# A change to a kernel

A Trainium2 kernel in Tile. Each change is traced through the code before it is run; then its result is given, and at the end why.

## The inputs

From the reference program:

~~~python
D_MODEL = 1024
BATCH = 1
SEQ = 1024
DEPTH = 1
HEAD_DIM = 64
RWKV_HEADS = 8
RWKV_WIDTH = RWKV_HEADS * HEAD_DIM
ATT_HEADS = 8
ATT_WIDTH = ATT_HEADS * HEAD_DIM
IDX_HEADS = 8
IDX_DIM = 64
DECAY_RANK = 64
AAA_RANK = 64
GATE_RANK = 128
MAX_TOPK = 256
Q_BLOCK = 128
ROPE_THETA = 10000.0
D_FF = ((8 * D_MODEL // 3 + 255) // 256) * 256
NORM_EPS = 1e-6
LNX_EPS = 64e-5
RWKV_COLS = 3 * RWKV_WIDTH + DECAY_RANK + AAA_RANK + GATE_RANK
ATT_COLS = 3 * ATT_WIDTH
IDX_COLS = IDX_HEADS * IDX_DIM + IDX_DIM + IDX_HEADS
GATE_COLS = 2 * D_MODEL
IN_COLS = RWKV_COLS + ATT_COLS + IDX_COLS + GATE_COLS
kernel_name = "hybrid_rwkv7_dsa_gated_block"
_drawn_inputs = setup_inputs
def setup_inputs(seed: int = 0) -> dict:
    key = jax.random.key(seed)
    ks = jax.random.split(key, 24)
    nrm = lambda k, shape, s: jax.random.normal(k, shape, jnp.float32) * s
    return {
        "x": jax.random.normal(ks[0], (BATCH, SEQ, D_MODEL), jnp.float32),
        "norm1_g": 1.0 + nrm(ks[1], (D_MODEL,), 0.05),
        "w_in": nrm(ks[2], (D_MODEL, IN_COLS), D_MODEL ** -0.5),
        "tshift_mu": jax.random.uniform(ks[3], (RWKV_COLS,), jnp.float32),
        "w_decay_up": nrm(ks[4], (DECAY_RANK, RWKV_WIDTH), 0.5 * DECAY_RANK ** -0.5),
        "w0": nrm(ks[5], (RWKV_WIDTH,), 0.5),
        "a_up": nrm(ks[6], (AAA_RANK, RWKV_WIDTH), 0.5 * AAA_RANK ** -0.5),
        "a0": nrm(ks[7], (RWKV_WIDTH,), 0.5),
        "g_up": nrm(ks[8], (GATE_RANK, RWKV_WIDTH), GATE_RANK ** -0.5),
        "k_k": 0.85 + nrm(ks[9], (RWKV_WIDTH,), 0.05),
        "k_a": 1.0 + nrm(ks[10], (RWKV_WIDTH,), 0.05),
        "r_k": nrm(ks[11], (RWKV_HEADS, HEAD_DIM), 0.1),
        "lnx_g": 1.0 + nrm(ks[12], (RWKV_WIDTH,), 0.05),
        "lnx_b": nrm(ks[13], (RWKV_WIDTH,), 0.01),
        "w_o_rwkv": nrm(ks[14], (RWKV_WIDTH, D_MODEL), RWKV_WIDTH ** -0.5),
        "w_o_att": nrm(ks[15], (ATT_WIDTH, D_MODEL), ATT_WIDTH ** -0.5),
        "w_out": nrm(ks[16], (D_MODEL, D_MODEL), D_MODEL ** -0.5),
        "norm2_g": 1.0 + nrm(ks[17], (D_MODEL,), 0.05),
        "w_ffn_in": nrm(ks[18], (D_MODEL, 2 * D_FF), D_MODEL ** -0.5),
        "w_ffn_out": nrm(ks[19], (D_FF, D_MODEL), D_FF ** -0.5),
        "normf_g": 1.0 + nrm(ks[20], (D_MODEL,), 0.05),
    }
def setup_inputs(seed=0):
    import zlib
    import numpy as np
    out = dict(_drawn_inputs(seed))
    spreads = {}
    factors = {'w_decay_up': 2.862, 'k_k': 50.771, 'k_a': 2.728, 'lnx_g': 3.531, 'lnx_b': 25.071}
    for name, (base, spread) in spreads.items():
        noise = np.random.default_rng([zlib.crc32(name.encode()), seed]).standard_normal(out[name].shape)
        drawn = base * np.exp(spread * noise) if base else spread * noise
        out[name] = __import__('jax').numpy.asarray(drawn.astype(out[name].dtype))
    for name, factor in factors.items():
        out[name] = (out[name] * factor).astype(out[name].dtype)
    return out
~~~

## The kernel

This version passes the check below. Parts that the changes do not touch are left out, as marked.

~~~python
import math
from collections import deque
from contextlib import ExitStack, nullcontext
import numpy as np
import concourse.bass as bass
import concourse.tile as tile
from concourse import mybir
from concourse._compat import with_exitstack
F32 = mybir.dt.float32
F32R = mybir.dt.float32r
BF16 = mybir.dt.bfloat16
I32 = mybir.dt.int32
# ... lines 13 to 20 left out
HT = 512
NFF = 22
GROUPS = [(0, 8), (8, 8), (16, 6)]
BLOCKED = range(3, 16)
HB = HT // 2
# ... lines 26 to 38 left out
def block_kernel(ctx: ExitStack, tc: tile.TileContext, ins: dict, outT: bass.AP, outR: bass.AP, stop=None, dbg=None):
    nc = tc.nc
    V, A, G, T, SY = nc.vector, nc.scalar, nc.gpsimd, nc.tensor, nc.sync
    cp = ctx.enter_context(tc.tile_pool(name="cp", bufs=1))
    wp = ctx.enter_context(tc.tile_pool(name="wp", bufs=2))
    tp = ctx.enter_context(tc.tile_pool(name="tp", bufs=4))
    dp = ctx.enter_context(tc.tile_pool(name="dp", bufs=1, space=bass.MemoryType.DRAM))
# ... lines 46 to 52 left out
    G.dma_start(kc, ins["consts"][:, 0:2, :])
# ... lines 54 to 62 left out
    widx = cp.tile([128, 8, 8], F32, name="widx")
    halo = cp.tile([128, 14], F32, name="halo")
    smp = ctx.enter_context(tc.tile_pool(name="smp", bufs=1, side="right"))
    smp.tile([128, 48], F32, name="edge")
    def scratch(name, shape):
        return [dp.tile(shape, F32, name=f"{name}{h}") for h in range(2)]
    d_rw = {ct: dp.tile([n, 128, S], F32, name=f"d_rw{ct}")
            for ct, n in ((CT_R, 4), (CT_K, 4), (CT_V, 4), (CT_WA, 1), (CT_GD, 1))}
    d_q = scratch("d_q", [2, 8, 64, HT])
    d_k = scratch("d_k", [4, 4, 64, HT])
    d_v = scratch("d_v", [4, 128, HT])
    d_iq = scratch("d_iq", [2, 8, 64, HT])
    d_ik = scratch("d_ik", [2, 64, HT])
    d_g = scratch("d_g", [16, 128, HT])
# ... lines 77 to 82 stand in the diff
    d_bs = [dp.tile([2, 4, 256], F32, name=f"d_bs{q}") for q in range(4)]
    d_n = [dp.tile([64, 32, 32], F32, name=f"d_n{q}") for q in range(4)]
    d_w = [dp.tile([64, 32, 32], F32, name=f"d_w{q}") for q in range(4)]
    def acc():
        return psA.tile([128, HT], F32, tag="acc", name="acc")
    def mix():
        return psM.tile([128, HT], F32, tag="mix", name="mix")
    def tmp():
        return tp.tile([128, HT], F32, tag="tmp", name="tmp")
    def split(hi, lo, x):
        A.activation(hi, x, AF.Copy)
        V.tensor_tensor(lo, x, hi.bitcast(F32), op=ALU.subtract)
    owed = []
    def pay():
        while owed:
            hi, lo, x = owed.pop()
            V.tensor_tensor(lo, x, hi.bitcast(F32), op=ALU.subtract)
    wq = [SY]
    def raw_weights(src, nk=8):
        st = wp.tile([128, nk, 128], F32, tag="wst", name="wst", bufs=3)
        wq[0].dma_start(st, src)
        return st
    def weights(src, nk=8, rush=True, st=None, pool=None):
        with tc.high_priority() if rush else nullcontext():
            if st is None:
                st = raw_weights(src, nk)
            hi, lo = ((pool or wp).tile([128, nk, 128], F32R, tag=tag, name=tag, bufs=8 if pool else None)
                      for tag in ("whi", "wlo"))
            split(hi, lo, st)
        return hi, lo
    def mm3(ps, w, act, nk=8, wk=0, ak=0, tok=None):
        whi, wlo = w
        ahi, alo = act
        tok = slice(0, HT) if tok is None else tok
# ... lines 117 to 125 left out
    def mm3_last(pss, ws, act, nk, tok=slice(0, HT), within=False):
# ... lines 127 to 146 left out
    def pump(n):
        credit[0] += n
        while credit[0] > 0 and fill:
            try:
                credit[0] -= abs(next(fill[0]))
            except StopIteration:
                fill.popleft()
        if not fill:
            credit[0] = 0
    beside, left = [None], [None]
    def ticks(n, m):
        for i in range(m):
            pump(n * (i + 1) // m - n * i // m)
            next(beside[0], None)
    def run(*gens):
        for g in gens:
            for _ in g:
                pass
    def run_over(gen):
        for n in gen:
            if n < 0:
                pump(-n)
    def blend(a, b, n, m):
        a, b = iter(a), iter(b)
        while a is not None or b is not None:
            for _ in range(n):
                if a is not None:
                    y = next(a, None)
# ... lines 175 to 178 left out
            for _ in range(m):
                if b is not None:
                    y = next(b, None)
# ... lines 182 to 185 left out
    def act_tiles(pool, tag, tags=None):
        hi, lo = ((tags or (f"{tag}hi", f"{tag}lo"))[i] for i in range(2))
        return (pool.tile([128, 8, HT], F32R, tag=hi, name=f"{tag}hi"),
                pool.tile([128, 8, HT], F32R, tag=lo, name=f"{tag}lo"))
    def opened(side, name, **kw):
        stack = ExitStack()
        return stack, stack.enter_context(tc.tile_pool(name=name, bufs=1, side=side, reuse_waits="tile", **kw))
    class Rms:
        def __init__(self, h, tok=slice(0, HT)):
# ... lines 195 to 204 left out
        def columns(self, rs2=None):
# ... lines 206 to 213 left out
            G.tensor_tensor(rs2[:, :n], rs[:, :n], mhalf[:, :n], op=ALU.pow)
# ... lines 215 to 226 left out
    def gsplit(hi, lo, x, gcol):
        g = par[:, gcol:gcol + 1]
        A.activation(hi, x, AF.Copy, scale=g)
        V.scalar_tensor_tensor(lo, x, g, hi.bitcast(F32), op0=ALU.mult, op1=ALU.subtract)
    def load_x(half, h, js):
        src = ins["xT"][:, half * HT:(half + 1) * HT].rearrange("(k p) t -> p k t", p=128)
        for j in js:
            SY.dma_start(h[:, j, :], src[:, j, :])
    rows = [None, None]
    def proj(ct, us, out, off=0):
        w = weights(ins["w_in"][ct])
        for half, u in enumerate(us):
            ps = acc()
            o = off if half == 0 else 0
            yield from mm3(ps[:, :HT - o], w, u, tok=slice(o, HT))
# ... lines 242 to 247 left out
        V.tensor_tensor(y, x, rows[half], op=ALU.mult)
        A.activation(s, y, AF.Copy, scale=omu[:, ct:ct + 1])
# ... lines 250 to 256 left out
    def proj_rwkv(us, pj, groups):
        for g0, n in groups:
            for j in range(n):
                st = stage(pj)
                yield from proj(g0 + j, us, lambda half, ps: shifted(st, half, g0 + j, ps))
                if g0 in (CT_R, CT_K, CT_V) and j % 2:
                    d, t = (swapped(x) for x in (d_rw[g0][j], st.rearrange("p h t -> p (h t)")))
                    for i in range(2):
                        SY.dma_start(d[:, :, i, :], t[:, :, 1 - i, :])
                else:
                    SY.dma_start(d_rw[g0][j], st.rearrange("p h t -> p (h t)"))
    def rope_a(cs, ps, half, off=0, scale=1.0):
# ... lines 269 to 273 left out
    def rope_b(cs, ps, ab, pj, dst, half, off=0, scale=1.0):
        n, t0 = HT - off, half * HT + off
        for i, op in ((1, ALU.subtract), (0, ALU.add)):
# ... lines 277 to 281 left out
            for rows_, d in dst:
                SY.dma_start(d[:, :, :, off:].rearrange("i h (p s) t -> s (h p) i t", s=2)[1 - i],
                             st[rows_, :, :n].bitcast(F32))
    def proj_rope(ct, us, pj, cs, dst, scale=1.0, off=0, acc=acc):
        wa, wb = weights(ins["w_in"][ct]), weights(ins["w_in"][ct + 1])
        for half, u in enumerate(us):
            o = off if half == 0 else 0
            ps = acc()
            yield from mm3(ps[:, :HT - o], wa, u, tok=slice(o, HT))
            ab = rope_a(cs, ps, half, o, scale)
            ps = acc()
            yield from mm3(ps[:, :HT - o], wb, u, tok=slice(o, HT))
            rope_b(cs, ps, ab, pj, dst(half), half, o, scale)
    def rope_one(cs, x, half):
        c = slice(half * HT, (half + 1) * HT)
# ... lines 297 to 303 left out
    def first(us, xp, pj, cp2, cs):
        hs = [xp[half].tile([128, 8, HT], F32, tag=f"h{half}", name="h") for half in range(2)]
        order = [(0, 0), 0, 1, (1, 0), 2, 3, (0, 1), 4, (1, 1), 5, 6, 7]
        sts = [wp.tile([128, 8, 128], F32, tag="wst", name="wst", bufs=3) for _ in range(2)]
        for x in order:
            if isinstance(x, int):
                load_x(0, hs[0], (x,))
            else:
                c = slice(4 * x[1], 4 * x[1] + 4)
                SY.dma_start(sts[x[0]][:, c], ins["w_in"][(CT_IK, CT_WA)[x[0]]][:, c])
        load_x(1, hs[1], range(8))
        SY.dma_start(cs, ins["rope"])
        ws = [tuple(wp.tile([128, 8, 128], F32R, tag=tag, name=tag) for tag in ("whi", "wlo")) for _ in range(2)]
# ... lines 317 to 319 left out
        for _ in range(9):
            T.matmul(warm[:, 0:128], zero, zero, start=True, stop=True)
        for half, h in enumerate(hs):
            for x in order:
                if isinstance(x, int):
                    gsplit(us[half][0][:, x, :], us[half][1][:, x, :], h[:, x, :], P_N1 + x)
                elif half == 0:
                    c = slice(4 * x[1], 4 * x[1] + 4)
# ... lines 328 to 332 left out
                    tc.keep_in_program_order(V.tensor_tensor(wlo[:, c], st[:, c], whi[:, c].bitcast(F32), op=ALU.subtract))
            sqs.append(Rms(h))
# ... lines 335 to 338 left out
            for i, k in ((0, 0), (0, 1), (1, 0), (1, 1), *((i, k) for k in range(2, 8) for i in range(2))):
                whi, wlo = ws[i]
                for n, (w, u) in enumerate(((whi, uhi), (wlo, uhi), (whi, ulo))):
                    T.matmul(pss[i], w[:, k, :], u[:, k, :], start=k == n == 0, stop=k == 7 and n == 2)
            raw = cp2.tile([128, HT], F32, tag=f"raw{half}", name="raw")
            A.activation(raw, pss[0], AF.Copy)
            wa = cp2.tile([128, HT], F32, tag=f"wa{half}", name="wa")
            A.activation(wa, pss[1], AF.Copy)
            raws.append((raw, wa))
# ... lines 348 to 352 left out
        def shift():
# ... lines 354 to 356 left out
            SY.dma_start(d_rw[CT_WA][0], st.rearrange("p h t -> p (h t)"))
        def rest():
            for half in range(2):
# ... lines 360 to 362 left out
                for i in range(2):
                    SY.dma_start(d_ik[half].rearrange("c (p s) t -> s p c t", s=2)[i],
                                 kst[32 * i:32 * i + 32, :, :].bitcast(F32))
        return sqs, scale, rest, shift, raws
    def proj_iq(us, pj, cs, between, sqs, scale, rest, shift, raws):
# ... lines 368 to 371 left out
        yield from mm3(psa[0][:, :HT - off], wa, us[0], tok=slice(off, HT))
# ... lines 373 to 375 left out
        for half, o in enumerate((off, 0)):
# ... lines 377 to 383 left out
        for half in range(2):
# ... lines 385 to 392 left out
    def proj_v(us, pj):
# ... lines 394 to 404 left out
        for j in range(4):
            def out(half, ps):
                if len(prev) > 1:
                    flip(*prev.pop(0))
                raw = tmp()
# ... lines 410 to 454 left out
    def rwkv(half, p, consts, ready=None, settled=None):
# ... lines 456 to 458 left out
        for q in range(2 * half, 2 * half + 2):
            c0 = q % 2 * 256
            def load(tag, ct, n):
                t = p.tile([128, n, 256], F32, tag=tag, name=tag)
                (G if q == 0 else SY).dma_start(t, d_rw[ct][:, :, q * 256:(q + 1) * 256].rearrange("c p t -> p c t"))
                return t
# ... lines 465 to 503 left out
            def sums(x):
# ... lines 505 to 662 left out
            both = [(h, pa, 64 - 64 * pa, 64 * pa) for h in range(8) for pa in range(2)]
# ... lines 664 to 714 left out
            for pr in range(2):
                yb = p.tile([128, 2, 512], F32, tag=("P", "x6")[pr], name="yb")
                yc, y2 = yb[:, 0, :], yb[:, 1, :]
                for pa in range(2):
                    c = 2 * pr + pa
                    at = [(pa ^ x, 64 - 64 * (pa ^ x), 64 * (pa ^ x)) for x in range(2)]
# ... lines 721 to 791 left out
    def masks(bp, p):
        caus = p.tile([128, 128], F32, name="caus")
        bias, kept = {}, {}
        for b in range(8):
            n = (b + 1) * 128
            if b in LATE:
                kept[b] = bp.tile([128, n], F32, name=f"kept{b}")
# ... lines 799 to 841 left out
        V.tensor_scalar(t, si, 31, 0x7fffffff, op0=ALU.arith_shift_right, op1=ALU.bitwise_and)
        V.tensor_tensor(si, si, t, op=ALU.bitwise_xor)
# ... lines 844 to 876 left out
        V.tensor_tensor(top, z, sgn, op=ALU.mult)
# ... lines 878 to 886 left out
        V.tensor_scalar(z, sgn, 32767.5, None, op0=ALU.mult)
# ... lines 888 to 890 left out
        V.tensor_tensor(low, z, sgn, op=ALU.mult)
# ... lines 892 to 906 left out
    def attend(half, p, bias):
        blocks, nk = blocks_of[half], (half + 1) * HT
        def load(hp, behind=None):
            eng = G
            k = p.tile([128, 2, 2, nk], F32R, tag="k", name="k", bufs=2)
            if behind is not None:
                for h in range(half + 1):
                    G.tensor_copy(k[:, 0, 0, h * HT:h * HT + 2], behind)
            for h in range(half + 1):
                for e in range(2):
                    eng.dma_start(k[64 * e:64 * e + 64, :, :, h * HT:(h + 1) * HT].rearrange("p i g t -> p (i g) t")
                                  .bitcast(F32), d_k[h][hp].rearrange("c p t -> p c t"))
            v = p.tile([128, nk // 128, 128], F32, tag="v", name="v", bufs=2)
            for h in range(half + 1):
                eng.dma_start(v[:, 4 * h:4 * h + 4, :],
                              d_v[h][:, :, hp * 128:(hp + 1) * 128].rearrange("t p c -> p t c"))
            return k, [], v
# ... lines 924 to 938 left out
        def load_q(hp, part):
            q = p.tile([128, 2, 256], F32R, tag="q", name="q", bufs=2 + 2 * half)
            for i in range(2):
                G.dma_start(q[64 * i:64 * i + 64, :, :].bitcast(F32),
                            d_q[half][i, 2 * hp:2 * hp + 2, :, part * 256:part * 256 + 256].rearrange("g p t -> p g t"))
            kqv[hp][1].append(q)
        def logits(hp, bi, e, kqv, sm):
# ... lines 946 to 951 left out
            for ci, (c, w) in enumerate(pieces(n)):
# ... lines 953 to 961 left out
        def logits3(bi, kqv, sm):
            k, q, v = kqv
            b = blocks[bi]
            n, toks = (b + 1) * 128, slice(bi * 128, bi * 128 + 128)
            Ls = [p.tile([128, nk], F32, tag="L", name="L", bufs=4) for _ in range(2)]
            mxs = [smp.tile([128, 2], F32, tag="mx", name="mx", bufs=4) for _ in range(2)]
            parts = [(ci, slice(c, c + w), e, mix()[:, :w]) for ci, (c, w) in enumerate(pieces(n)) for e in range(2)]
            for ci in range(0, len(parts), 2):
                for x, (i, j) in enumerate(((0, 0), (1, 0), (0, 1))):
                    for _, cols, e, ps in parts[ci:ci + 2]:
                        r = slice(64 * e, 64 * e + 64)
                        T.matmul(ps, q[r, i, toks], k[r, j, cols], start=x == 0, stop=x == 2)
            for ci, cols, e, ps in parts:
# ... lines 975 to 981 left out
        def turn(bi, L):
            b, pts = blocks[bi], []
            for c in range(0, b + 1, 4):
# ... lines 985 to 990 left out
                pts.append(pt)
# ... lines 992 to 1002 left out
        def close2(ri, py, hp):
# ... lines 1004 to 1017 left out
            SY.dma_start(d_s[hp].rearrange("e (b t) -> (e b) t", b=4), rt[0:8, 0:128])
            return None, y
        def close3(x, hp):
            rb = tmp()
            for e in range(2):
                SY.dma_start(rb[64 * e:64 * e + 64, :], d_s[hp][e].partition_broadcast(64))
            return rb, x[1]
        def close4(x, hp):
            rb, y = x
            V.tensor_tensor(rb, y, rb, op=ALU.mult)
            SY.dma_start(d_yb[half][hp], rb)
        def close(closing):
            step, hp, x = closing.pop()
            if step == 2:
                closing.append((3 if half else 4, hp, close2(x, pys[hp], hp)))
            elif step == 3:
                closing.append((4, hp, close3(x, hp)))
            else:
                close4(x, hp)
# ... lines 1037 to 1039 left out
        for i in range(len(units) + 2 if half else 0):
# ... lines 1041 to 1049 left out
            if i >= 2:
# ... lines 1051 to 1053 left out
                values(bi2, ptss.pop(i - 2), kqv[hp2], pys[hp2])
# ... lines 1055 to 1057 left out
            if i >= 2:
                if bi2 == 3:
                    closing.append((2, hp2, ri))
                elif closing:
                    close(closing)
            if 0 <= i - 1 < len(units):
                ptss[i - 1] = []
                for e in range(2):
                    ptss[i - 1].append(turn(units[i - 1][1], Ls[i - 1][e]))
                    yield (5, 6)[e]
                    if e == 0 and i >= 2 and bi2 == 3:
                        close(closing)
        for i in range(0 if half else len(units) + 2):
            if i < len(units):
                hp, bi = units[i]
                if i == 0:
                    kqv[hp] = load(hp)
                    load_q(hp, 0)
                    load_q(hp, 1)
                if bi == 2 and hp < 3:
                    kqv[hp + 1] = load(hp + 1, sms[hp][:, 0, :] if half else None)
# ... lines 1079 to 1083 left out
            for e in range(2):
                if i < len(units):
                    Ls[i].append(logits(hp, bi, e, kqv[hp], sms[hp]))
                    yield 5 if half else (bi + 3) // 2
                if 0 <= i - 1 < len(units):
                    ptss.setdefault(i - 1, []).append(turn(units[i - 1][1], Ls[i - 1][e]))
                    yield 4 if half else (units[i - 1][1] + 3) // 2
            if i >= 2:
# ... lines 1092 to 1094 left out
                values(bi2, ptss.pop(i - 2), kqv[hp2], pys[hp2])
# ... lines 1096 to 1098 left out
                if bi2 == 3:
                    closing.append((2, hp2, ri))
                elif closing:
                    close(closing)
        while closing:
            yield -6
            close(closing)
    def merge(half, zp, zs):
        yt = yhi, ylo = act_tiles(zp, "y", ("s0", "s1"))
        mt = act_tiles(zp, "m", ("s2", "s3"))
        for j in range(8):
            SY.dma_start(ylo[:, j, :].bitcast(F32), (d_ya if j < 4 else d_yb)[half][j % 4])
        def gates(d):
            ga, gb = tmp(), tmp()
            SY.dma_start(ga, d_g[half][d])
            SY.dma_start(gb, d_g[half][8 + d])
# ... lines 1115 to 1120 left out
        ahead = [weights(ins["w_o"][d]) for d in range(2)] if half == 0 else []
        for d in range(8):
            w = ahead[d] if d < len(ahead) else weights(ins["w_o"][d])
# ... lines 1124 to 1131 left out
            with tc.high_priority() if pb else nullcontext():
# ... lines 1133 to 1141 left out
            V.scalar_tensor_tensor(mt[1][:, d, :], ga, 0.5, mt[0][:, d, :].bitcast(F32), op0=ALU.mult,
                                   op1=ALU.subtract)
        yield -10
        h = zp.tile([128, 8, HT], F32, tag="s0", name="h")
        load_x(half, h, range(8))
        sq = Rms(h)
        zt = zhi, zlo = act_tiles(zp, "z", ("s1", "s3")) if half == 0 else (None, None)
# ... lines 1149 to 1152 left out
        for d in range(8):
# ... lines 1154 to 1159 left out
            if half == 0:
                A.activation(zhi[:, d, :], h[:, d, :], AF.Copy, scale=par[:, P_N2 + d:P_N2 + d + 1])
            SY.dma_start(d_h[half][d], h[:, d, :])
            sq.add(d)
        if half == 1:
            zs.append(sq)
            return
        for d in range(8):
            V.scalar_tensor_tensor(zlo[:, d, :], h[:, d, :], par[:, P_N2 + d:P_N2 + d + 1],
                                   zhi[:, d, :].bitcast(F32), op0=ALU.mult, op1=ALU.subtract)
        zs.extend((zt, sq))
    def mm3_two(pss, w, act):
        (whi, wlo), (ahi, alo) = w, act
        for terms in (((whi, ahi), (wlo, ahi)), ((whi, alo),)):
            for j, ps in enumerate(pss):
# ... lines 1175 to 1179 left out
    def mm3_late(pss, ws, act):
        ahi, alo = act
        for ks in (range(7), range(7, 8)):
            for ps, (whi, wlo) in zip(pss, ws):
# ... lines 1184 to 1187 left out
        for ps, (whi, _) in zip(pss, ws):
# ... lines 1189 to 1191 left out
    def ffn_in(f, zs, gi):
        z, sq = zs[:2]
        g0, gn = GROUPS[gi]
        for j in range(gn):
            pg, pu = acc(), acc()
            src = [ins["w_ffn_in"][2 * (g0 + j) + i] for i in range(2)]
            if gi == j == 0:
                ws = [weights(x) for x in src]
                first_ = mm3_late([pg, pu], ws, z)
                for i, n in enumerate(first_):
# ... lines 1202 to 1204 left out
                zs.append(sq.row())
                yield 4
            else:
                yield from mm3(pg, weights(src[0]), z)
                yield from mm3(pu, weights(src[1]), z)
# ... lines 1210 to 1215 left out
            left[0] = V.tensor_tensor(t, t, x, op=ALU.mult)
            pay()
            if gi == 0 and j == 2:
                A.activation(f[0][:, j, :], t, AF.Copy)
                owed.append((f[0][:, j, :], f[1][:, j, :], t))
            else:
                split(f[0][:, j, :], f[1][:, j, :], t)
    def ffn_out(half, f, gi):
        gn = GROUPS[gi][1]
        pay()
        src, dst = d_h[half], d_h[half]
        if half == 0:
            src, dst = (d_r if gi else d_h[0]), d_r
        def w(d):
            return weights(ins["w_fo0"][gi, d], gn)
        pss = [acc() for _ in range(2)]
# ... lines 1232 to 1244 stand in the diff
            self.xs = xs
        def __getitem__(self, at):
            return self.xs[at[1]][:, at[2]]
    def out_first(h, f, sqs):
        gn = GROUPS[-1][1]
        sqs.append(Rms(h))
        for d in range(8):
            G.dma_start(h[:, d, :], d_r[d])
        def w(d):
            return weights(ins["w_fo1"][d], gn)
        pss = [acc()]
        yield from mm3_last(pss, [w(0)], f, gn)
        for d in range(8):
            if d < len(pss):
                ps = pss[d]
            else:
                ps = acc()
                yield from mm3(ps, w(d), f, nk=gn)
            V.tensor_tensor(h[:, d, :], h[:, d, :], ps, op=ALU.add)
            sqs[0].add(d)
    def norm_out(half, sq, shared=(), stores=None, held=()):
# ... lines 1266 to 1275 left out
        for k in [*shared, *(k for k in range(8) if k not in (*shared, *held)), *held]:
# ... lines 1277 to 1279 left out
            if k in shared:
                G.tensor_tensor(u, u, row, op=ALU.mult)
# ... lines 1282 to 1284 left out
            if k in shared:
                stores.append((dst, u))
            else:
                SY.dma_start(dst, u)
    def finish_out(half, zp, f, beside):
        gn, n = GROUPS[-1][1], HT - 128
        tok, last = slice(0, n), slice(n, HT)
        h = zp.tile([128, 8, HT], F32, tag="s1", name="h")
        for d in range(8):
            G.dma_start(h[:, d, :], d_h[half][d])
        with tc.tile_pool(name="wf", bufs=1, side="left", reuse_waits="tile") as wf:
            whi, wlo = (wf.tile([128, 8, gn, 128], F32R, name=f"wf{i}") for i in range(2))
# ... lines 1297 to 1299 left out
            G.dma_start(grow, ins["normf"].partition_broadcast(128))
            def w(d):
                with tc.high_priority():
                    split(whi[:, d], wlo[:, d], raw_weights(ins["w_fo1"][d], gn))
                return whi[:, d], wlo[:, d]
            sq = Rms(h, tok)
            pss = [acc()[:, :n] for _ in range(3)]
            run(mm3_last(pss, [w(d) for d in range(3)], f, gn, tok))
            for d in range(8):
                if d < 3:
                    ps = pss[d]
                else:
                    ps = acc()[:, :n]
                    run(mm3(ps, w(d), f, nk=gn, tok=tok))
                V.tensor_tensor(h[:, d, tok], h[:, d, tok], ps, op=ALU.add)
                sq.add(d)
                if d in (2, 3, 4):
                    next(beside, None)
# ... lines 1318 to 1325 left out
            next(before)
            for g, (c, m) in enumerate(((0, 4), (4, 2), (6, 2))):
                cols = slice(c * 128, (c + m) * 128)
                ps = acc()[:, :m * 128]
                for k in range(gn):
                    for a, b in ((f[0], whi), (f[1], whi), (f[0], wlo)):
                        T.matmul(ps, a[:, k, last], b[:, c:c + m, k, :], start=k == 0 and a is f[0] and b is whi,
                                 stop=k == gn - 1 and b is wlo)
# ... lines 1334 to 1336 left out
                    if (g, k) in ((0, 2), (1, 3)):
                        next(before, None)
                x, sum_ = tmp()[:, :m * 128], ss[:, g:g + 1]
                if g < 2:
                    with tc.high_priority():
                        V.tensor_tensor(hT[:, cols], hT[:, cols], ps, op=ALU.add)
                    A.activation(x, hT[:, cols], AF.Square, accum_out=sum_)
                    with tc.high_priority():
# ... lines 1345 to 1350 left out
            total = V.tensor_scalar(sum_, sum_, 1.0 / D, ss[:, 1:2], op0=ALU.mult, op1=ALU.add)
            with tc.issue_after(total.ins):
                next(before, None)
            rs = ss[:, 3:4]
            G.tensor_tensor(rs, sum_, mhalf[:, 0:1], op=ALU.pow)
            A.activation(out[:, 0:512], hT[:, 0:512], AF.Copy, scale=rs)
            A.dma_start(outR[:, 0:512], out[:, 0:512])
            V.scalar_tensor_tensor(out[:, cols], ps, rs, grow[:, cols], op0=ALU.mult, op1=ALU.mult)
            V.tensor_scalar(out[:, 512:768], hT[:, 512:768], rs, None, op0=ALU.mult)
            SY.dma_start(outR[:, 512:1024], out[:, 512:1024])
    def ffn(zp, zs):
        for gi in range(len(GROUPS) - 1):
            f = act_tiles(zp, "f", ("s2", "s0"))
# ... lines 1364 to 1374 stand in the diff
        b = {(r, c): h[:, 4 * r:4 * r + 4, HB * c:HB * c + HB] for r in range(2) for c in range(2)}
        ts = {i: tuple(op.tile([128, 4, HB], F32R, name=f"t{i}{n}") for n in ("hi", "lo")) for i in range(1, 5)}
        def steps():
            for k in range(8):
                V.scalar_tensor_tensor(h[:, k, :], h[:, k, :], par[:, P_N2 + k:P_N2 + k + 1], row,
                                       op0=ALU.mult, op1=ALU.mult)
                G.dma_start(d_z[1][k], h[:, k, :])
                split(zhi[:, k, :], zlo[:, k, :], h[:, k, :])
                yield
            x, y = b[0, 0], b[0, 1]
            V.tensor_tensor(x, x, y, op=ALU.subtract)
            split(*ts[1], x)
            yield
            V.tensor_tensor(y, b[1, 1], y, op=ALU.subtract)
            for i, o in ((2, b[1, 1]), (4, b[1, 0])):
                V.scalar_tensor_tensor(x, x, -1.0, o, op0=ALU.mult, op1=ALU.subtract)
                split(*ts[i], x)
                yield
            split(*ts[3], y)
            yield
        return z, ts, steps()
    def product(ps, w, a, opens=False):
        (whi, wlo), (ahi, alo) = w, a
        for k in range(4):
            T.matmul(ps, whi[:, k, :], ahi[:, k, :], start=opens and k == 0, stop=False, skip_group_check=True)
# ... lines 1400 to 1406 stand in the diff
            raw = wr[0].tile([128, 4, 4, 128], F32, tag="raw", name="raw", bufs=2)
            def steps():
                g, u = (raw_weights(ins["w_ffn_in"][2 * J + i]) for i in range(2))
                for i, a, b in ((0, u[:, 0:4], u[:, 4:8]), (3, g[:, 0:4], u[:, 0:4])):
                    V.tensor_tensor(raw[:, i], a, b, op=ALU.add)
                    yield
                V.tensor_tensor(raw[:, 1], raw[:, 0], g[:, 0:4], op=ALU.add)
                V.tensor_tensor(raw[:, 2], raw[:, 1], g[:, 4:8], op=ALU.add)
                yield
                for i in (0, 2):
                    split(hi[:, i:i + 2], lo[:, i:i + 2], raw[:, i:i + 2])
                    yield
                gs = weights(None, st=g, rush=False)
                yield
                split(hi[:, 4], lo[:, 4], u[:, 4:8])
                w = [tuple(x[:, 4 * i:4 * i + 4] for x in gs) for i in range(2)]
                out.extend(w + [(hi[:, i], lo[:, i]) for i in range(5)])
                while True:
                    yield
            return steps()
        ready, nxt, prev = {}, [iter(())], []
        def other(J):
            if J in BLOCKED:
                ready[J] = []
                nxt[0] = prepare(J, ready[J])
            else:
                nxt[0] = iter(())
        def last_block():
            x, w, m5, t, j, f = prev.pop()
            product(x, w, ts[4])
# ... lines 1437 to 1439 left out
        def pair(J, j, f, ends):
            a11, a12, s1, s2, s4, s3, a22 = ready.pop(J)
            x, y, p = mix()[:, :HB], acc()[:, :HB], mix()[:, :HB]
            c, m5 = tmp(), wr[1].tile([128, HB], F32, tag="m5", name="m5", bufs=2)
            product(x, a11, zb[0, 0], True)
            A.activation(c[:, :HB], x, AF.Copy)
            next(nxt[0], None)
            yield 6
            product(y, s1, ts[1], True)
            A.activation(m5, y, AF.Copy)
            next(nxt[0], None)
            yield 6
            product(p, a12, zb[1, 0], True)
            V.tensor_tensor(c[:, :HB], c[:, :HB], p, op=ALU.add)
            next(nxt[0], None)
            yield 6
            product(x, s2, ts[2])
            A.activation(c[:, HB:], x, AF.Copy)
            next(nxt[0], None)
            yield 6
            if prev:
                last_block()
                yield 6
            t = tmp()
            def low():
                product(y, s4, zb[1, 1])
                V.tensor_tensor(c[:, HB:], c[:, HB:], y, op=ALU.add)
                A.activation(t, c, AF.Silu)
                next(nxt[0], None)
            def high():
                product(x, s3, ts[3])
                V.tensor_tensor(m5, x, m5, op=ALU.add)
                next(nxt[0], None)
            for step in ((high, low) if ends else (low, high)):
                step()
                yield 6
            for _ in range(2):
                next(nxt[0], None)
            prev.append((x, a22, m5, t, j, f))
            if ends:
                last_block()
                yield 6
        for gi, (g0, gn) in enumerate(GROUPS[:-1]):
            f = act_tiles(zp, "f", ("s2", "s0"))
            for j in range(gn):
# ... lines 1485 to 1491 stand in the diff
                pss = [acc(), acc()]
                for i, ps in enumerate(pss):
                    for n in mm3(ps, weights(ins["w_ffn_in"][2 * J + i]), z):
                        yield n
                    for _ in range(4):
                        next(nxt[0], None)
                    next(steps, None)
                t = tmp()
                A.activation(t, pss[0], AF.Silu)
                V.tensor_tensor(t, pss[1], t, op=ALU.mult)
                split(f[0][:, j, :], f[1][:, j, :], t)
            if gi == 0:
                done, left = 0, 24 * gn
                for n in ffn_out(1, f, gi):
                    yield n
                    if done < left - 48 <= done + n:
                        other(g0 + gn)
                    elif done >= left - 48:
                        next(nxt[0], None)
                    done += n
                for _ in range(8):
                    next(nxt[0], None)
        kept.append(f)
# ... lines 1515 to 1521 stand in the diff
            self.p, self.b22 = p, (z1hi[:, 4:8], z1lo[:, 4:8])
# ... lines 1523 to 1558 stand in the diff
            out = self.ready[J] = {}
            p = self.p
            def steps():
                g, u = (raw_weights(ins["w_ffn_in"][2 * J + i]) for i in range(2))
                a, b = slice(0, 4), slice(4, 8)
                hi, lo = weights(None, st=g, rush=False)
                out["a11"], out["a12"] = ((hi[:, c], lo[:, c]) for c in (a, b))
                yield
                s = p.tile([128, 4, 128], F32, tag="s", name="s")
                V.tensor_tensor(s, u[:, a], u[:, b], op=ALU.add)
                V.tensor_tensor(g[:, a], g[:, a], u[:, a], op=ALU.subtract)
                V.tensor_tensor(u[:, a], u[:, b], g[:, a], op=ALU.subtract)
                yield
                hi, lo = (wp.tile([128, 8, 128], F32R, tag=tag, name=tag) for tag in ("whi", "wlo"))
                split(hi[:, a], lo[:, a], s)
                split(hi[:, b], lo[:, b], u[:, a])
                out["s1"], out["s2"] = ((hi[:, c], lo[:, c]) for c in (a, b))
                yield
                V.tensor_tensor(g[:, b], g[:, b], u[:, a], op=ALU.subtract)
                hi, lo = (p.tile([128, 8, 128], F32R, tag=f"c{n}", name=f"c{n}") for n in ("hi", "lo"))
                split(hi, lo, g)
                out["s3"], out["s4"] = ((hi[:, c], lo[:, c]) for c in (a, b))
                yield
                hi, lo = (p.tile([128, 4, 128], F32R, tag=f"a{n}", name=f"a{n}") for n in ("hi", "lo"))
                split(hi, lo, u[:, b])
                out["a22"] = hi, lo
                while True:
                    yield
            return steps()
        def step(self):
            next(self.nxt, None)
        def last(self):
            x, w, m5, c1, c2, d0, d1 = self.prev.pop()
# ... lines 1592 to 1596 left out
        def pair(self, J, d0, d1, ends):
            w, t = self.ready.pop(J), self.t
            x, y, p = mix(), acc(), mix()
            c1, m5 = tmp(), tp.tile([128, HT], F32, tag="sacc", name="m5", bufs=2)
            product(x, w["a11"], self.b11, True)
            A.activation(c1, x, AF.Copy)
            yield
            product(y, w["s1"], t[1], True)
            A.activation(m5, y, AF.Copy)
            yield
            product(p, w["a12"], self.b21, True)
            V.tensor_tensor(c1, c1, p, op=ALU.add)
            self.step()
            yield
            c2 = tmp()
            product(x, w["s2"], t[2])
            A.activation(c2, x, AF.Copy)
            self.step()
            yield
            if self.prev:
                self.last()
                yield
            next(self.now)
            A.activation(c1, c1, AF.Silu)
            product(y, w["s4"], self.b22)
            V.tensor_tensor(c2, c2, y, op=ALU.add)
            self.step()
            yield
            product(x, w["s3"], t[3])
            V.tensor_tensor(m5, x, m5, op=ALU.add)
            A.activation(c2, c2, AF.Silu)
            self.step()
            yield
            self.prev.append((x, w["a22"], m5, c1, c2, d0, d1))
            if ends:
                self.last()
                yield
        def begin(self, J):
            self.now, self.nxt = self.nxt, self.prepare(J) if J < NFF else iter(())
        def pairs(self, f):
            g0, gn = GROUPS[-1]
            self.outputs()
            his, los = ([x[:, 6 + j, :] for j in range(2)] + [y[:, j, :] for j in range(4)] for x, y in zip(f, self.f0))
            for j in range(gn):
                self.begin(g0 + j + 1)
                yield from self.pair(g0 + j, (his[j], los[j]), tuple(x[:, j, :] for x in f), j == gn - 1)
            self.first = Tiles(his), Tiles(los)
# ... lines 1644 to 1648 left out
    for half in (1, 0):
        st, up = opened("left", f"up{half}")
        su.append(st)
        us.insert(0, act_tiles(up, f"u{half}"))
    sb, bp = opened("right", "bp")
    sc_, cp2 = opened("right", "cs")
    caus, bias, kept = masks(bp, cp2)
    cs = cp2.tile([128, 2, S], F32, name="cs")
    sx = [opened("right", f"xp{half}") for half in range(2)]
    spj, pj = opened("left", "pj")
    run(proj_iq(us, pj, cs, proj_rwkv(us, pj, [(CT_GD, 1)]), *first(us, [p for _, p in sx], pj, cp2, cs)))
    for st, _ in reversed(sx):
        st.close()
    ss, sp = opened("right", "se")
    ss1, sp1 = opened("right", "se1")
    fill.append(chain(proj_rwkv(us, pj, [(CT_K, 4), (CT_R, 4), (CT_V, 4)]), proj_qk(us, pj, cs)))
    pump(64)
    scs = scores(sp, sp1, caus, kept)
    ss1.close()
    junkl = bp.tile([128, S], I8, name="junkl")
    with tc.tile_pool(name="se2", bufs=1, side="right", reuse_waits="tile") as sp2:
        order = [5, 2, 4, 3]
        for b in order + LATE:
            image(scs[b], sp2.tile([128, (b + 1) * 128], I32, tag="im", name="im", bufs=2))
            pump(10)
        junk = [sp2.tile([128, S], BF16, tag=f"junk{i}", name="junk") for i in range(2)]
        for y in select(sp2, [scs[b] for b in order], order, 2, bias, *junk,
                        lambda n: sp2.tile([128, S], BF16, tag="mk", name="mk", bufs=4)[:, :n]):
            pump((17, 18, 22)[y])
    run(*fill)
    fill.clear()
    fill.append(proj_v(us, pj))
    beside[0] = select(bp, [kept[b] for b in LATE], LATE, 0, bias, None, junkl,
                  lambda n: tmp().bitcast(BF16)[:, :n])
    fill.append(proj_gates(0, us[0], range(16)))
    ss.close()
    sc_.close()
    wq[0] = A
    sr, rp = opened("right", "rw")
    consts = rwkv_consts(rp)
    at0 = []
    def att0():
        spj.close()
        su.pop().close()
        at0.append(opened("right", "at0"))
        gates = proj_gates(1, us[1], range(16))
        for _ in range(16):
            yield next(gates)
        yield from blend(attend(0, at0[0][1], bias), gates, 2, 2)
    fill.append(att0())
    rwkv(0, rp, consts)
    zps, z0, merging = [], [], []
    def ready():
        run(*fill)
        fill.clear()
        at0[0][0].close()
        su.pop().close()
        zps.append(opened("left", "zp0"))
        merging.append(merge(0, zps[0][1], z0))
        next(merging[0])
    def settled():
        next(merging[0])
        fill.append(chain(merging[0], ffn(zps[0][1], z0)))
    rwkv(1, rp, consts, ready, settled)
    wq[0] = SY
    sz0, zp0 = zps[0]
    sr.close()
    with tc.tile_pool(name="at1", bufs=1, side="right", reuse_waits="tile") as ap:
# ... lines 1717 to 1729 stand in the diff
    row = z1[0].row()
    pump(4)
    z, ts, steps = operands(zp1, op, z1[0], row)
    for _ in range(8):
        next(steps)
        pump(9)
    run(*fill)
# ... lines 1737 to 1758 stand in the diff
    run(out_first(h, both.first, sq0))
    sj.close()
    finish_out(1, zp1, f, norm_out(0, sq0[0]))
    sz1.close()
def _consts():
    i = np.arange(128)
    p, f = i[:, None], i[None, :]
    k = np.zeros((128, 3, 128), np.float32)
    k[:, K_ID] = p == f
    k[:, K_ONE] = 1.0
    k[:, K_CAUS] = np.where(f <= p, 0.0, NEG)
    return k
def _rope():
    inv = (np.float32(1.0) / np.power(np.float32(10000.0), np.arange(32, dtype=np.float32) * np.float32(2.0)
# ... lines 1773 to 1816 left out
def kernel(**inputs):
# ... lines 1818 to 1821 left out
    ins = {k: nc.dram_tensor(f"in_{k}", v.shape, mybir.dt.from_np(v.dtype), kind="ExternalInput").ap()
# ... lines 1823 to 1830 left out
~~~

## The check

Each version is built for the chip and then run in the instruction-level simulator with its race detector on. The run must end, and the outputs must be finite and agree with the reference within bounds. A version can fail by a data race, a semaphore race, a deadlock, NaN or inf, wrong values, a read of memory that it has not written, or a refusal by the build. The simulator fills memory that was never written with NaN and refuses most reads of bytes that still belong to an earlier tile. Tile gives a tile its slot at its first write; tiles of one tag take their slots in the order in which the code first writes them, while other ready work may be reordered; a deadlock over slots is found when the kernel is built.

## Change 1, to the kernel above

~~~diff
--- before.py
+++ after.py
@@ -77,6 +77,7 @@
     d_h = scratch("d_h", [8, 128, HT])
     d_r = dp.tile([8, 128, HT], F32, name="d_r")
     d_z = scratch("d_z", [8, 128, HT])
+    d_t = {i: dp.tile([4, 128, HT], F32, name=f"d_t{i}") for i in range(1, 5)}
     d_ya = scratch("d_ya", [4, 128, HT])
     d_yb = scratch("d_yb", [4, 128, HT])
     d_s = dp.tile([4, 2, HT], F32, name="d_s")
@@ -1232,13 +1233,15 @@
         yield from mm3_last(pss, [w(d) for d in range(len(pss))], f, gn, within=half == 1)
         for d in range(8):
             t = tmp()
-            SY.dma_start(t, src[d])
+            early = half == 0 and gi
+            (G if early else SY).dma_start(t, src[d])
             if d < len(pss):
                 ps = pss[d]
             else:
                 ps = acc()
                 yield from mm3(ps, w(d), f, nk=gn)
-            V.tensor_tensor(t, t, ps, op=ALU.add)
+            with tc.high_priority() if early else nullcontext():
+                V.tensor_tensor(t, t, ps, op=ALU.add)
             SY.dma_start(dst[d], t)
     class Tiles:
         def __init__(self, xs):
@@ -1364,11 +1367,34 @@
             yield from ffn_in(f, zs, gi)
             yield from ffn_out(0, f, gi)
     def park(p, row):
+        def load(k):
+            t = p.tile([128, HT], F32, tag="n", name="n", bufs=4)
+            G.dma_start(t, d_h[0][k])
+            return t
+        ts = [load(k) for k in range(4)]
         for k in range(8):
-            t = p.tile([128, HT], F32, name=f"n{k}")
-            G.dma_start(t, d_h[0][k])
+            t = ts.pop(0)
             V.scalar_tensor_tensor(t, t, par[:, P_N2 + k:P_N2 + k + 1], row, op0=ALU.mult, op1=ALU.mult)
             G.dma_start(d_z[0][k], t)
+            if k < 4:
+                ts.append(load(4 + k))
+            yield
+    def joint_sums(p):
+        def load(k):
+            ts = []
+            for half in range(2):
+                for r in range(2):
+                    t = p.tile([128, HT], F32, tag="n", name="n", bufs=4)
+                    G.dma_start(t, d_z[half][4 * r + k])
+                    ts.append(t)
+            return ts
+        for k in range(4):
+            z11, z21, z12, z22 = load(k)
+            yield
+            for i, out, x, y in ((1, z11, z12, z11), (3, z12, z22, z12), (2, z22, z22, z11), (4, z21, z21, z22)):
+                V.tensor_tensor(out, x, y, op=ALU.subtract)
+                G.dma_start(d_t[i][k], out)
+                yield
     def operands(zp, op, sq, row):
         h = sq.h
         z = zhi, zlo = act_tiles(zp, "z", ("s1", "s3"))
@@ -1400,7 +1426,7 @@
             T.matmul(ps, whi[:, k, :], alo[:, k, :], start=False, stop=False, skip_group_check=True)
         for k in range(4):
             T.matmul(ps, wlo[:, k, :], ahi[:, k, :], start=False, stop=k == 3, skip_group_check=True)
-    def ffn_blocked(zp, z, ts, steps, wr, kept):
+    def ffn_blocked(zp, z, ts, steps, wr, kept, sums):
         zb = {(r, c): tuple(x[:, 4 * r:4 * r + 4, HB * c:HB * c + HB] for x in z) for r in range(2) for c in range(2)}
         def prepare(J, out):
             hi, lo = (wr[0].tile([128, 5, 4, 128], F32R, tag=f"b{n}", name=f"b{n}", bufs=2) for n in ("hi", "lo"))
@@ -1485,7 +1511,10 @@
                 J = g0 + j
                 if J in BLOCKED:
                     other(J + 1 if j < gn - 1 else -1)
-                    yield from pair(J, j, f, j == gn - 1 or J + 1 not in BLOCKED)
+                    for i, n in enumerate(pair(J, j, f, j == gn - 1 or J + 1 not in BLOCKED)):
+                        yield n
+                        if i < 5 and J > BLOCKED[0]:
+                            next(sums, None)
                     continue
                 if J + 1 in BLOCKED:
                     other(J + 1)
@@ -1515,7 +1544,6 @@
     class Joint:
         def __init__(self, p, z1):
             z1hi, z1lo = z1
-            self.raw = [p.tile([128, 4, HT], F32, tag=f"f0{n}", name="raw") for n in ("hi", "lo")]
             self.t = {1: (z1hi[:, 0:4], z1lo[:, 0:4])}
             for i in (2, 4, 3):
                 self.t[i] = tuple(p.tile([128, 4, HT], F32R, name=f"j{i}{n}") for n in ("hi", "lo"))
@@ -1523,36 +1551,30 @@
             self.z0 = tuple(p.tile([128, 8, HT], F32R, name=f"z0{n}") for n in ("lo", "hi"))[::-1]
             self.b11, self.b21 = (tuple(x[:, 4 * r:4 * r + 4] for x in self.z0) for r in range(2))
             self.ready, self.nxt, self.now, self.prev = {}, iter(()), iter(()), []
+        def operand(self, parts, src, q):
+            hi, lo = parts
+            two = [slice(2 * i, 2 * i + 2) for i in range(2)]
+            for c in two:
+                q.dma_start(lo[:, c].bitcast(F32), src[c].rearrange("k p t -> p k t"))
+            yield
+            for c in two:
+                for k in range(c.start, c.stop):
+                    A.activation(hi[:, k], lo[:, k].bitcast(F32), AF.Copy)
+                V.tensor_tensor(lo[:, c], lo[:, c].bitcast(F32), hi[:, c].bitcast(F32), op=ALU.subtract)
+                yield
         def mixed(self):
-            t, (zhi, zlo) = self.t, self.z0
-            r1, r2 = self.raw
-            for j in range(4):
-                for r in range(2):
-                    G.dma_start(zlo[:, 4 * r + j, :].bitcast(F32), d_z[0][4 * r + j])
-                    G.dma_start(t[3][1 - r][:, j, :].bitcast(F32), d_z[1][4 * r + j])
-            z11, z21 = (zlo[:, 4 * r:4 * r + 4, :].bitcast(F32) for r in range(2))
-            z12, z22 = t[3][1].bitcast(F32), t[3][0].bitcast(F32)
-            two = [slice(2 * i, 2 * i + 2) for i in range(2)]
-            def less(out, x, y):
-                for c in two:
-                    V.tensor_tensor(out[:, c], x[:, c], y[:, c], op=ALU.subtract)
+            t = self.t
+            first = [self.operand(self.b11, d_z[0][0:4], G), self.operand(t[1], d_t[1], G),
+                     self.operand(self.b21, d_z[0][4:8], G)]
+            rest = [self.operand(t[i], d_t[i], SY) for i in (2, 3, 4)]
+            for x in first:
+                next(x)
+            yield
+            for x, ahead in zip(first + rest, rest + [iter(())] * 3):
+                next(ahead, None)
+                for _ in range(2):
+                    next(x)
                     yield
-            def parts(hi, lo, x):
-                for c in two:
-                    for k in range(c.start, c.stop):
-                        A.activation(hi[:, k], x[:, k], AF.Copy)
-                    V.tensor_tensor(lo[:, c], x[:, c], hi[:, c].bitcast(F32), op=ALU.subtract)
-                    yield
-            yield from less(r1, z12, z11)
-            yield from parts(*self.b11, z11)
-            yield from less(r2, z22, r1)
-            yield from parts(*t[1], r1)
-            yield from less(r1, z21, r2)
-            yield from parts(*self.b21, z21)
-            yield from parts(*t[2], r2)
-            yield from less(r2, z22, z12)
-            yield from parts(*t[3], r2)
-            yield from parts(*t[4], r1)
         def outputs(self):
             self.f0 = [self.p.tile([128, 4, HT], F32R, tag=f"f0{n}", name=f"f0{n}") for n in ("hi", "lo")]
         def prepare(self, J):
@@ -1717,13 +1739,15 @@
         pump(130)
         for n in attend(1, ap, bias):
             pump(abs(n))
-    szn, zn = opened("left", "zn")
-    park(zn, z0[2])
-    szn.close()
     sb.close()
     (sz1, zp1), z1, f1, sq0 = opened("right", "zp1"), [], [], []
     sop, op = opened("right", "op")
-    run_over(merge(1, zp1, z1))
+    parking = park(op, z0[2])
+    for i, n in enumerate(merge(1, zp1, z1)):
+        if n < 0:
+            pump(-n)
+        elif i > 8 and i % 4 == 0:
+            next(parking, None)
     pump(14)
     z1[0].columns()
     pump(14)
@@ -1737,22 +1761,20 @@
     fill.clear()
     sz0.close()
     sw, wr0 = opened("left", "wr")
-    run(ffn_blocked(zp1, z, ts, steps, [wr0, op], f1))
+    run(ffn_blocked(zp1, z, ts, steps, [wr0, op], f1, joint_sums(op)))
     sop.close()
     sw.close()
     sj, jp = opened("left", "jp")
     both = Joint(jp, z)
     mixing = both.mixed()
     both.begin(GROUPS[-1][0])
+    next(mixing)
+    order = [mixing] * 8 + [both.nxt] + [mixing] * 2 + [both.nxt] * 2 + [mixing] * 2 + [both.nxt] * 2
     done = 0
     for n in ffn_out(1, f1[0], 1):
-        next(mixing, None)
         done += n
-        if done > 172:
-            with tc.high_priority():
-                both.step()
-    for _ in mixing:
-        pass
+        while order and done >= 16 + 11 * (15 - len(order)):
+            next(order.pop(0), None)
     f = act_tiles(zp1, "f", ("s2", "s0"))
     run(both.pairs(f))
     h = zp1.tile([128, 8, HT], F32, tag="s3", name="h")
~~~

### Trace

1. The diff, hunk by hunk:
- `d_t` adds four DRAM tiles [4,128,512].
- `ffn_out`: for half 0, gi 1, the load of `t` moves to `G` and the add becomes high priority. It uses tag `tmp` and the acc banks.
- `park` becomes a generator over tag `n`, bufs=4. `joint_sums` is new, on the same tag; it reads `d_z` and writes `d_t`.
- `ffn_blocked` takes `sums` and advances it inside `pair`.
- `Joint` loses `raw`; `operand` and a new `mixed` load `b11`, `b21` and `t` from `d_z` and `d_t`.
- The driver drops `zn`, advances `park` inside `merge(1)`, and advances `mixing` and `both.nxt` from a list `order` inside `ffn_out(1, f1[0], 1)`.

2. `ffn_out`, early loads. `t` is an SBUF tile and `d_r` is DRAM, so a `G` DMA is legal. The add reads one PSUM operand on VectorE, as before. The stores of `d_r` in gi 0 precede the loads in code, on tracked DRAM tiles. The new priority moves an add, but its inputs still gate it. Nothing open here.

3. `park` slots. Loads 0..3 fill four slots. At k=0: multiply, store to `d_z[0][0]`, then `load(4)` into slot 0 after that store. At k=3, `load(7)` goes into slot 3. At k=7 there is no further load. Each store on the `G` queue waits for a multiply whose load was issued earlier on that queue, so no cycle arises.

4. Does `park` reach k=7? Eight advances are needed: i=12,16,...,40, or 44 if the -10 lands on one. Nothing drains the generator afterwards, and `mm3`'s body and parts of `merge` are left out. The passing code helps: it stepped `both` only where `done > 172`, and `pair(16)` needs `w["a22"]` after one `next(self.now)`, so at least four steps came from there. The total is 8 x 24 = 192, matching `24 * gn`. Four yields between 173 and 192 mean about 6 units or fewer each, hence about four or more yields per 24-unit product. `merge` has the equivalent of sixteen such products, about 64 yields if its products yield alike. Index 44 is then inside. The granularity in `merge` itself is not printed.

5. `row`. `z0[2]` is read later than before, during `merge(1)`, where `Rms(h)` and `sq.add` run. Could the new sums take the row's slot? Rms is left out. If they shared a tag, the new writer would wait for park's reads, and park's chain waits on nothing in `merge(1)`. `z1[0].row()` still comes after `merge`.

6. `joint_sums` arithmetic. `load` returns half 0 r 0, half 0 r 1, half 1 r 0, half 1 r 1, matching `z11, z21, z12, z22`. The updates give z11 := z12-z11 (t1); z12 := z22-z12 (t3); z22 := z22-t1 (t2); z21 := z21-t2 (t4). The removed code had r1 = z12-z11, r2 = z22-r1, then z21-r2 for `t[4]` and z22-z12 for `t[3]`. The four agree, and no overwritten value is needed raw afterwards.

7. `joint_sums` count. There are 5 yields per k, so 20 advances. J=4..15 give 12 pairs, and i<5 gives 60 advances; `pair` yields at least six times. All of `d_t` is written. `d_z[1]` was stored by the eight `next(steps)`, before `ffn_blocked`.

8. `operand`. Three advances: two DMAs, chunk 0, chunk 1. The DMA writes `lo` viewed as F32 with [2 k] blocks, partition from p, so dim 0 carries partitions. ScalarE then writes `hi`, and VectorE subtracts in place at identical addresses, as the removed `parts` did for `b11`. `t[1]` overwrites `z1hi/z1lo[:, 0:4]`; the reads in `ffn_blocked` come earlier in code, and `b22` is rows 4..7.

9. `mixed` count. One yield after the first three loads, then 6 x 2 = 12, so 13. The zip starts `t2`, `t3`, `t4` one by one before their chunks. The driver takes 1 + 8 + 2 + 2 = 13. `both.nxt` gets 1 + 2 + 2 = 5, which covers a22. `order` has 17 entries; pop p needs done >= 16 + 11(p-2). The first is -6, the last 170, below the 173 that step 4 shows is reached.

10. Slots `whi`/`wlo`, bufs=2. `both.nxt` is at p = 8, 11, 12, 15, 16: thresholds 82, 115, 126, 159, 170. Weights of d are made at about 24d: w(3) at 72, w(4) at 96, w(5) at 120, w(6) at 144, w(7) at 168. The tag order is thus w(3), a11/a12, w(4), w(5), s1/s2, w(6), w(7). Previously both held tiles came after w(7). Now w(6) meets two held slots: is that a deadlock? The a11/a12 tile is released by `product(x, a11...)` and `product(p, a12...)`. Both write `mix` tiles, not `acc`, so the order of the `acc` tag does not put them behind the first writes of d=6 and d=7. Their operands `b11`, `b21` are finished by the sixth chunk, earlier. These matmuls are ready work and may be placed ahead of the stalled `mm3` of d=6. Their slot then goes to w(6), and after its matmuls to w(7). The s1 product writes `acc` y, behind ps(7), but w(7) no longer needs the s1/s2 slot. The chain closes without a cycle, though it depends on reordering.

11. Tag `wst`, bufs=3: g and u hold two from step 1 of `prepare`, leaving one for w(4)..w(6). That one is freed by each split. g is freed by the split into `c`, u by the split into `a`, both in `jp`. No cycle here either.

12. Space. In `ffn_blocked`: zp1 64 KiB, op 32 + 2 + 8 = 42, wr 16 + 40 = 56, sum 162. In `merge(1)`: zp0 64 + zp1 64 + op 42 = 170. The passing Joint phase held zp1 64 plus jp 48 + 32 + 16 + 2 + 8 + 4 = 110, sum 174, beside the same standing pools. Both changed phases are smaller.

13. Weighing. Arithmetic, counts and space close. The riskiest new access is the `whi`/`wlo` slot of w(6), closed by `x, y, p = mix(), acc(), mix()`, which leaves the a11 and a12 products free of the `acc` order, and by reordering. Second is park's last advance, whose yields in `merge` are partly unprinted. The forecast is that the version passes, with deadlock the main alternative.

Verdict before the run: it passes the check (chance of passing: 73 in 100).

### Result

The version deadlocked.

~~~text
DeadlockException: Deadlock detected!
Tile h_15786 (needed by I-15788, InstDMACopy from kernel.py::1255) is waiting for a slot of tag 's3' of pool 'zp1' (bufs=1); all of that tag's slots are held by zlo_12352.
Tile h_16027 (needed by I-16028, InstDMACopy from kernel.py::1297) is waiting for a slot of tag 's1' of pool 'zp1' (bufs=1); all of that tag's slots are held by zhi_12351.
Tile whi_14946 (needed by I-14948, InstActivation from kernel.py::94) is waiting for a slot of tag 'whi' (without tag= or offset=, a tile's tag is its name) of pool 'wp' (bufs=2); all of that tag's slots are held by whi_14834, whi_14914.
Tile wst_15073 (needed by I-15074, InstDMACopy from kernel.py::104) is waiting for a slot of tag 'wst' (without tag= or offset=, a tile's tag is its name) of pool 'wp' (bufs=3); all of that tag's slots are held by wst_14944, wst_14987, wst_15071.
If the tiles on a line above must be live at the same time, raise bufs= for their tag or give some of them another tag.
  line 1848, in kernel: with tile.TileContext(nc) as tc:
~~~

## Trying a fix

Step 10 found it, but counted on early products: whi_14946 is w(6), whi_14834 holds a11/a12, whi_14914 s1/s2; wst_14944, wst_14987 and wst_15071 are w(6), w(7) and pair 17's g. The s1/s2 tile must be first written after w(7), leaving w(4) to w(7) one slot.

~~~diff
--- before.py
+++ after.py
@@ -1770,10 +1770,12 @@
     both.begin(GROUPS[-1][0])
     next(mixing)
-    order = [mixing] * 8 + [both.nxt] + [mixing] * 2 + [both.nxt] * 2 + [mixing] * 2 + [both.nxt] * 2
+    order = [mixing] * 8 + [both.nxt] + [mixing] * 2 + [both.nxt] + [mixing] * 2
     done = 0
     for n in ffn_out(1, f1[0], 1):
         done += n
-        while order and done >= 16 + 11 * (15 - len(order)):
+        while order and done >= 16 + 11 * (12 - len(order)):
             next(order.pop(0), None)
+    for _ in range(3):
+        both.step()
     f = act_tiles(zp1, "f", ("s2", "s0"))
     run(both.pairs(f))
~~~

Only a11/a12 stays held while w(4) to w(7) take turns in the other slot; s1/s2 follows w(7). The list has 14 entries, the last due at 137, with 12 advances of mixing, and preparation still gets five steps. Holding g and u longer leaves one wst slot, enough for each later w(d). No space is added. The remaining risk is a hidden fault, chiefly whether park finishes inside merge, whose yields are partly unprinted. Chance of passing: 77 in 100.

The patched version passed the check.

The pass confirms that putting the s1/s2 step and the two after it behind `ffn_out` is enough; it does not show what held the early products back, and the patched version was not run on a chip. It cures the fault by writing those three steps after all of `ffn_out` in the code; ready work among them may still be placed earlier. "The s1/s2 tile must be first written after w(7)" is too strong: a tag of its own, if space were made for it, would be another place. Matching the numbers to tiles rests partly on `mm3`, whose body is left out.

## Why change 1 failed

A slot of `whi` comes free only when the last reader of its tile has been placed, and Tile keeps the first writes of one tag in code order. The readers of a11/a12 and s1/s2 are products of `pair(16)`, written after all of `ffn_out`, so two kept tiles in two slots leave none for the column weights still to come.

Before the change the guard `done > 172` made both kept tiles after the last of those weights. The message does not name the link that kept the early products of `pair(16)` from freeing a slot.

On a chip. The build stops while the instructions are being ordered, so no program exists and nothing reaches a chip.

The trace in hindsight. Step 10 found the place, asked "is that a deadlock?" and closed it wrongly: "These matmuls are ready work and may be placed ahead of the stalled `mm3` of d=6." That other ready work may be reordered does not show that this later product may be placed ahead of the earlier one which needs its slot. The step showed that `b11` and `b21` are written earlier in the code, not that those products would be placed.

Step 11's count of `wst` is not a second fault, but "That one is freed by each split" holds only while the split has a `whi` slot. Step 13 leaned on the same reordering, though it named this slot as the riskiest access. The thresholds of step 10 and the counts of 13 and 5 in step 9 recount correctly.

The other doubt, whether `park` reaches its last advance inside `merge`, caused no failure: the patched version leaves those lines alone and passes.

To carry over. When a change moves tiles kept for a later phase ahead of other first writes of the same tag, count the slots those tiles hold until the later phase, and do not count on that phase's work being scheduled early to free them.
